# A change to a kernel

A Trainium2 kernel in raw Bass for eight cores. Each change is traced through the code before it is run; then its result is given, and at the end why.

## The inputs

From the reference program:

~~~python
D_MODEL = 1024
BATCH = 4
SEQ = 4096
DEPTH = 1
MEM_LEN = 256
EPS = 1e-6
CONV_WIDTH = CONV_HEADS = None
CONV_K = 3
CONV_GROUPS = 8
CONV_DIM = D_MODEL
GM_HEADS = 8
GM_HEAD_DIM = D_MODEL // GM_HEADS
GM_DIM = GM_HEADS * GM_HEAD_DIM
CHUNK = 128
MIX_DIM = CONV_DIM + GM_DIM
IN_DIM = 4 * CONV_DIM + 3 * GM_DIM
X_HEADS = 4
X_HEAD_DIM = D_MODEL // X_HEADS
kernel_name = "hybrid_shortconv_gmlp_memxattn_block"
def setup_inputs(seed: int = 0) -> dict:
    key = jax.random.key(seed)
    ks = jax.random.split(key, 20)
    f32 = jnp.float32
    L = DEPTH
    nrm = lambda k, shape, scale: jax.random.normal(k, shape, f32) * scale
    return {
        "x": nrm(ks[0], (BATCH, SEQ, D_MODEL), 1.0),
        "mem": nrm(ks[1], (BATCH, MEM_LEN, D_MODEL), 1.0),
        "norm_mix_g": 1.0 + nrm(ks[2], (L, D_MODEL), 0.02),
        "w_in": nrm(ks[3], (L, D_MODEL, IN_DIM), D_MODEL ** -0.5),
        "conv_w": nrm(ks[4], (L, CONV_K, CONV_DIM), CONV_K ** -0.5),
        "gm_ln_g": 1.0 + nrm(ks[5], (L, GM_DIM), 0.02),
        "gm_ln_b": nrm(ks[6], (L, GM_DIM), 0.02),
        "gm_ws": nrm(ks[7], (L, GM_HEADS, CHUNK, CHUNK), 0.5 * CHUNK ** -0.5),
        "gm_bs": 1.0 + nrm(ks[8], (L, GM_HEADS, CHUNK), 0.02),
        "w_out": nrm(ks[9], (L, MIX_DIM, D_MODEL), MIX_DIM ** -0.5),
        "norm_x_g": 1.0 + nrm(ks[10], (L, D_MODEL), 0.02),
        "norm_mem_g": 1.0 + nrm(ks[11], (L, D_MODEL), 0.02),
        "w_q": nrm(ks[12], (L, D_MODEL, D_MODEL), D_MODEL ** -0.5),
        "w_kv": nrm(ks[13], (L, D_MODEL, 2 * D_MODEL), D_MODEL ** -0.5),
        "w_xo": nrm(ks[14], (L, D_MODEL, D_MODEL), D_MODEL ** -0.5),
        "norm_final_g": 1.0 + nrm(ks[15], (D_MODEL,), 0.02),
    }
~~~

## The kernel

This version passes the check below. Parts that the changes do not touch are left out, as marked.

~~~python
import numpy as np
from contextlib import ExitStack
import concourse.bass as bass
import concourse.mybir as mybir
from concourse.bass_utils import run_bass_kernel_spmd
F32 = mybir.dt.float32
BF16 = mybir.dt.bfloat16
AF = mybir.ActivationFunctionType
ALU = mybir.AluOpType
EPS = 1e-6
NCORES = 8
TOK = 2048
NT = 16
D = 1024
NSLOT = 7
PF = 3
NXS = 13
STAGE = list(range(5, 16)) + [1, 2]
NX1 = 4
NS2 = 3
REGB = 35200
W_EL = 8192
class Arena:
    def __init__(self, base_ap, nelem):
        self.base = base_ap
        self.n = nelem
        self.off = 0
    def alloc(self, free_shape, dtype):
        n = int(np.prod(free_shape))
        nb = n * (2 if dtype == F32 else 1)
        nb = (nb + 15) // 16 * 16
        assert self.off + nb <= self.n, ("arena overflow", self.off, nb, self.n)
        ap = self.base[:, self.off:self.off + nb]
        self.off += nb
        if dtype == F32:
            ap = ap.bitcast(F32)
        ap = ap[:, 0:n]
        if len(free_shape) == 2:
            ap = ap.rearrange("p (a b) -> p a b", a=free_shape[0])
        elif len(free_shape) == 3:
            ap = ap.rearrange("p (a b c) -> p a b c", a=free_shape[0], b=free_shape[1])
        elif len(free_shape) == 4:
            ap = ap.rearrange("p (a b c d) -> p a b c d", a=free_shape[0], b=free_shape[1], c=free_shape[2])
        return ap
GROUPS = [(kind, j, tg) for tg in range(2) for j in range(2) for kind in ("gc", "xa")]
GROUPS += [(kind, 2, tg) for tg in range(2) for kind in ("gc", "xa")]
GROUPS += [(kind, j, tg) for tg in (2, 3) for j in range(3) for kind in ("gc", "xa")]
GROUPS += [(kind, j, tg) for j in range(3) for tg in range(4) for kind in ("za", "gb")]
for _j in range(3, 8):
    if _j == 4:
        GROUPS += [(kind, c, 0) for kind in ("k", "vt") for c in range(8)]
    GROUPS += [(kind, _j, tg) for tg in range(4) for kind in ("gc", "xa")]
    GROUPS += [(kind, _j, tg) for tg in range(4) for kind in ("za", "gb")]
FOLD = [("M", k, hp) for k in range(8) for hp in range(2)] + [("O", c, cg) for c in range(8) for cg in range(2)]
def zb_groups(j):
    return [g for tg in range(4) for g in (("zb", j, tg), FOLD[4 * j + tg])]
def v_groups(i):
    return [("v", i, tt) for tt in range(4)]
def u_groups(i):
    return [("u", 4 * (i // 4) + hh, i % 4) for hh in range(4)]
for _j in range(7):
    GROUPS += zb_groups(_j)
GROUPS += v_groups(0) + zb_groups(7) + v_groups(1)
for _i in range(6):
    GROUPS += u_groups(_i) + v_groups(_i + 2)
GROUPS += u_groups(6) + u_groups(7)
GNO = {g: n for n, g in enumerate(GROUPS)}
KNO = {}
for _k in ("gc", "xa", "za", "gb", "zb", "v", "u", "k", "vt", "M", "O"):
    for _n, _g in enumerate([g for g in GROUPS if g[0] == _k]):
        KNO[_g] = _n + 1
BLOCKS = [(kind, j) for j in range(3) for kind in ("gc", "xa")]
BLOCKS += [(kind, j) for j in range(3) for kind in ("za", "gb")]
for _j in range(3, 8):
    BLOCKS += [("gc", _j), ("xa", _j), ("za", _j), ("gb", _j)]
BLOCKS += [("zb", j) for j in range(8)]
BLOCKS += [("u", j) for j in range(8)]
BNO = {b: n for n, b in enumerate(BLOCKS)}
COL = {"gb": 0, "gc": 1024, "xa": 2048, "za": 3072, "u": 4096, "zb": 5120}
NORM = list(range(16)) + [17, 18]
NPOS = {i: n + 1 for n, i in enumerate(NORM)}
ON_ACT = [1, 2, 5, 9, 13]
ON_DVE = [i for i in NORM if i not in ON_ACT]
def build_program():
    nc = bass.Bass("TRN2", target_bir_lowering=False)
    def din(name, shape):
        return nc.dram_tensor(name, list(shape), F32, kind="ExternalInput").ap()
    x_d = din("x", [TOK, D])
    xh_d = din("xh", [128, 16])
    mem_d = din("mem", [256, D])
    w_in_d = din("w_in", [48 * 128, D])
    w_v_d = din("w_v", [D, D])
    w_out_d = din("w_out", [2048, D])
    w_qt_d = din("w_qt", [D, D])
    w_kv_d = din("w_kv", [D, 2048])
    w_xo_d = din("w_xo", [D, D])
# ... lines 97 to 108 left out
    out_d = nc.dram_tensor("out", [TOK, D], F32, kind="ExternalOutput").ap()
# ... lines 110 to 114 left out
    with ExitStack() as es:
        def sb(name, shape, dt):
            return es.enter_context(nc.sbuf_tensor("sb_" + name, list(shape), dt))
        def sem(name):
            return es.enter_context(nc.semaphore("s_" + name))
        regA = sb("regA", [128, 16400], BF16)
        mixT = sb("mixT", [128, 16, 2048], BF16)
        wout = sb("wout", [128, 16, 1024], BF16)
        kT = sb("kT", [128, 8, 256], BF16)
# ... lines 124 to 131 left out
        mhalf = sb("mhalf", [128, 4], F32)
        regB = sb("regB", [128, REGB], BF16)
        psf = [es.enter_context(nc.psum_tensor("ps%d" % b, [128, 512], F32)) for b in range(8)]
        psT = {b: psf[b][:, :].bitcast(BF16) for b in range(4, 8)}
        hT = regA[:, 0:16400].rearrange("p (k n) -> p k n", k=8)
        wkv = wout[:, :, :].rearrange("p j n -> p (j n)").rearrange("p (k n) -> p k n", k=8)
        wqt = wout[:, 0:8, :]
        wxo = wout[:, 8:16, :]
        wv = [wout[:, 4 * cg:4 * cg + 4, :].rearrange("p j n -> p (j n)").rearrange("p (k n) -> p k n", k=8)
              for cg in range(2)]
        vo = regB[:, 0:W_EL].rearrange("p (k n) -> p k n", k=8)
        ar = Arena(regB, REGB)
        ybuf = ar.alloc([2, 2050], BF16)
        gcs = ar.alloc([2, 512], BF16)
        gch = ar.alloc([16], BF16)
        ccv = ar.alloc([2, 512], BF16)
        gbc = ar.alloc([2, 512], BF16)
        gbs = ar.alloc([2, 512], BF16)
        mT = ar.alloc([8, 256], BF16)
        assert ar.off >= W_EL, ar.off
        x1_off = ar.off
        hn = ar.alloc([4, 1024], BF16)
        sqj = ar.alloc([2, 1024], BF16)
        gmixb = ar.alloc([1024], F32)
        wsb = ar.alloc([8, 128], BF16)
        trilb = ar.alloc([128], BF16)
        late_end = ar.off
        wblk = ar.alloc([NSLOT, 8, 128], BF16)
        gv0 = ar.alloc([4, 512], BF16)
        nmr = ar.alloc([2, 16], F32)
        spt = ar.alloc([2, 512], BF16)
        gub = ar.alloc([2, 512], BF16)
        stt = ar.alloc([2, 16, 6], F32)
        mvv = ar.alloc([2, 16, 2], F32)
        rs4 = ar.alloc([2, 16], F32)
        tm4 = ar.alloc([2, 16], F32)
        ngm = ar.alloc([2, 16], F32)
        epsb = ar.alloc([1], F32)
        gmix8 = ar.alloc([8], F32)
        xh = ar.alloc([8, 2], F32)
        sqh = ar.alloc([8, 2], F32)
        xhg = ar.alloc([8, 2], F32)
        hsum = ar.alloc([2], F32)
        hroot = ar.alloc([2], F32)
        hrs = ar.alloc([2], F32)
        ss = ar.alloc([19], F32)
        rs = ar.alloc([19], F32)
        tms = ar.alloc([19], F32)
        Rb = ar.alloc([8, 128], F32)
        WcT = ar.alloc([8, 128], BF16)
        gv = [gv0, kT[:, :, :].rearrange("p c m -> p (c m)").rearrange("p (a b) -> p a b", a=4)]
        grow = Rb.rearrange("p h s -> p (h s)")
        ident32 = WcT.rearrange("p h t -> p (h t)").bitcast(F32)[:, 0:128]
        ones32 = wsb.rearrange("p h s -> p (h s)").bitcast(F32)[:, 0:128]
        ar.off = x1_off
        km = ar.alloc([8, 1024], BF16)
        assert ar.off <= late_end, (ar.off, late_end)
        ar = Arena(regA, 16400)
        x1 = ar.alloc([NX1, 1024], F32)
        gfin = ar.alloc([1024], F32)
        x1b = ar.alloc([2, 1024], BF16)
        x1T = ar.alloc([2, 8, 128], BF16)
        sq2 = ar.alloc([1024], BF16)
        ar = Arena(regB, late_end + NSLOT * 1024)
        ar.off = late_end
        Pb = ar.alloc([2, 1024], BF16)
        PT = ar.alloc([2, 8, 128], BF16)
        ssa = ar.alloc([NS2], F32)
        ssb = ar.alloc([NS2], F32)
        tma = ar.alloc([NS2], F32)
        tmb = ar.alloc([NS2], F32)
        rsa = ar.alloc([NS2], F32)
        rsb = ar.alloc([NS2], F32)
        smx = ar.alloc([2, 4], F32)
        nmx = ar.alloc([2, 4], F32)
        den = ar.alloc([2, 4], F32)
        rden = ar.alloc([2, 4], F32)
        def xst(i):
            return mixT[:, STAGE[i % NXS if i < 16 else i - 14], :].bitcast(F32)
        def yrow(j):
            if j == 2:
                return mixT[:, 3:5, :].rearrange("p j n -> p (j n)")[:, 0:2050]
            return ybuf[:, j % 2, :]
        def haloat(j):
            return 4 * j if j < 3 else 0
        def tbank(i):
            return psT[4 + i % 4]
        def dst_of(i):
            if i < 16:
                return hT, 2 + i * 128, 0, 128
            return mT, (i - 17) * 128, 0, 128
        s_ident, s_grow, s_gmem, s_gx = sem("ident"), sem("grow"), sem("gmem"), sem("gx")
        s_convw, s_lng, s_lnb, s_bsb = sem("convw"), sem("lng"), sem("lnb"), sem("bsb")
        s_wsb, s_tril, s_gfin = sem("wsb"), sem("tril"), sem("gfin")
        s_x = {i: sem("x%d" % i) for i in NORM}
        s_wb = [sem("wb%d" % n) for n in range(NSLOT)]
        s_wkv = [sem("wkv%d" % n) for n in range(4)]
        s_wout = [sem("wout%d" % n) for n in range(4)]
        s_wqt, s_wxo = sem("wqt"), sem("wxo")
        s_wv = [sem("wv%d" % n) for n in range(2)]
        s_x1 = [sem("x1_%d" % n) for n in range(NX1)]
        s_st = [sem("st%d" % n) for n in range(NX1)]
        s_xh, s_gmix8 = sem("xh"), sem("gmix8")
        s_const, s_idb, s_gp, s_gmixb = sem("const"), sem("idb"), sem("gp"), sem("gmixb")
        s_sd, s_rsm = sem("sd"), sem("rsm")
        s_hq, s_hs, s_hm, s_hd = sem("hq"), sem("hs"), sem("hm"), sem("hd")
        s_hr, s_hg, s_hh = sem("hr"), sem("hg"), sem("hh")
        s_sq, s_tms, s_rs, s_hn, s_T = sem("sq"), sem("tms"), sem("rs"), sem("hn"), sem("T")
        s_hTa, s_hTd = sem("hTa"), sem("hTd")
        s_mm = sem("mm")
        s_of = {k: sem("ev_" + k) for k in ("gc", "xa", "za", "gb", "zb", "v", "u", "k", "vt", "M", "O")}
        s_halo, s_gch, s_yh = sem("halo"), sem("gch"), sem("yh")
        s_cv, s_gbc, s_a = sem("cv"), sem("gbc"), sem("a")
        s_wsm, s_wsT, s_wct, s_wsum, s_rb = sem("wsm"), sem("wsT"), sem("wct"), sem("wsum"), sem("rb")
        s_st4, s_mv, s_t4, s_r4, s_p4, s_n4 = sem("st4"), sem("mv"), sem("t4"), sem("r4"), sem("p4"), sem("n4")
        s_ab, s_sp, s_spt, s_bu, s_b = sem("ab"), sem("sp"), sem("spt"), sem("bu"), sem("b")
        s_s1, s_xa1, s_sqa, s_tma, s_rsa = sem("s1"), sem("xa1"), sem("sqa"), sem("tma"), sem("rsa")
        s_xb, s_nT, s_tb, s_sc, s_mx, s_nb = sem("xb"), sem("nT"), sem("tb"), sem("sc"), sem("mx"), sem("nb")
        s_E, s_rd, s_P, s_PT, s_pt, s_xo = sem("E"), sem("rd"), sem("P"), sem("PT"), sem("pt"), sem("xo")
        s_dx, s_dp = [sem("dx0"), sem("dx1")], [sem("dp0"), sem("dp1")]
        s_xa2, s_sqb, s_tmb, s_rsb, s_fin = sem("xa2"), sem("sqb"), sem("tmb"), sem("rsb"), sem("fin")
        def back_of(i):
            return (s_hTa, ON_ACT.index(i) + 1) if i in ON_ACT else (s_hTd, ON_DVE.index(i) + 1)
        def n_act(upto):
            return len([i for i in ON_ACT if i in upto])
        def n_dve(upto):
            return len([i for i in ON_DVE if i in upto])
        def ringno(j, tg):
            return 4 * j + tg
        def pairno(j, tg):
            return KNO["gc", j, tg] - 1
        def haloes(j):
            return max(1, j - 1)
        def head(m):
            return 4 * (m // 16) + m % 4, m // 4 % 4
        S1B, SCB, OUTB, XTB, PTB = (6, 7), (0, 1), (2, 3), 4, 5
        SPB = (3, 4, 5)
        def pe_transpose(e, i):
            e.wait_ge(s_hn, NPOS[i])
            before = [t for t in NORM[:NPOS[i] - 1] if t % 4 == i % 4]
            if before:
                gone, val = back_of(before[-1])
                e.wait_ge(gone, val)
            pT = tbank(i)
            for kc in range(8):
                ins = e.transpose(out=pT[:, kc * 128:(kc + 1) * 128], in_=hn[:, i % 4, kc * 128:(kc + 1) * 128],
                                  identity=ident[:])
            ins.then_inc(s_T, 1)
        def pe_bank(e, g):
            n = GNO[g]
            if n >= 3:
                was = GROUPS[n - 3]
                e.wait_ge(s_of[was[0]], KNO[was])
            return psf[n % 3]
        def pe_group(e, kind, j, tg):
            bi = BNO[kind, j]
            slot = bi % NSLOT
            if tg == 0:
                e.wait_ge(s_wb[slot], 16 * (bi // NSLOT + 1))
            ps = pe_bank(e, (kind, j, tg))
            for k in range(8):
                ins = e.matmul(out=ps[:, :], lhsT=wblk[:, slot, k, :], rhs=hT[:, k, 2 + tg * 512:2 + (tg + 1) * 512],
                               start=(k == 0), stop=(k == 7))
            ins.then_inc(s_mm, 1)
        def pe_piece(e, kind, j, tg, tt):
            bi = BNO[kind, j]
            slot = bi % NSLOT
            if tt == 0:
                if tg == 0:
                    e.wait_ge(s_wb[slot], 16 * (bi // NSLOT + 1))
                pe_bank(e, (kind, j, tg))
            there, val = back_of(4 * tg + tt)
            e.wait_ge(there, val)
            ps = psf[GNO[kind, j, tg] % 3]
            lo = 2 + (4 * tg + tt) * 128
            for k in range(8):
                ins = e.matmul(out=ps[:, tt * 128:(tt + 1) * 128], lhsT=wblk[:, slot, k, :], rhs=hT[:, k, lo:lo + 128],
                               start=(k == 0), stop=(k == 7))
            if tt == 3:
                ins.then_inc(s_mm, 1)
        def pe_hsum(e):
            e.wait_ge(s_const, 4)
            e.wait_ge(s_hs, 1)
            e.matmul(out=psf[3][:, 16:18], lhsT=ones32, rhs=hsum[:], start=True, stop=True).then_inc(s_hm, 1)
        def pe_halo(e, j):
            if j == 0:
                e.wait_ge(s_hh, 1)
            if j >= 3:
                e.wait_ge(s_gch, haloes(j - 1))
            c = haloat(j)
            for kind, off in (("gc", c), ("xa", c + 2)):
                slot = BNO[kind, j] % NSLOT
                for k in range(8):
                    ins = e.matmul(out=psf[3][:, off:off + 2], lhsT=wblk[:, slot, k, :], rhs=hT[:, k, 0:2],
                                   start=(k == 0), stop=(k == 7))
            if j >= 2:
                ins.then_inc(s_halo, 1)
        def pe_kv(e):
            e.wait_ge(s_hTd, len(ON_DVE))
            for n in range(16):
                kind, c = ("k", n) if n < 8 else ("vt", n - 8)
                if n % 4 == 0:
                    e.wait_ge(s_wkv[n // 4], 16)
                ps = pe_bank(e, (kind, c, 0))
                for k in range(8):
                    ins = e.matmul(out=ps[:, 0:256], lhsT=wkv[:, k, n * 128:(n + 1) * 128], rhs=mT[:, k, :],
                                   start=(k == 0), stop=(k == 7))
                ins.then_inc(s_mm, 1)
        def pe_fold(e, g):
            kind, a, b = g
            ps = pe_bank(e, g)
            if kind == "M":
                if (a, b) == (0, 0):
                    e.wait_ge(s_wqt, 16)
                    e.wait_ge(s_of["k"], 8)
                for hh in range(2):
                    h = 2 * b + hh
                    for kk in range(2):
                        ins = e.matmul(out=ps[:, hh * 256:(hh + 1) * 256], lhsT=wqt[:, 2 * h + kk, a * 128:(a + 1) * 128],
                                       rhs=kT[:, 2 * h + kk, :], start=(kk == 0), stop=(kk == 1))
            else:
                if (a, b) == (0, 0):
                    e.wait_ge(s_wxo, 16)
                    e.wait_ge(s_of["vt"], 8)
                h, mt = divmod(a, 2)
                for kk in range(2):
                    ins = e.matmul(out=ps[:, :], lhsT=vT[:, 2 * h + kk, mt * 128:(mt + 1) * 128],
                                   rhs=wxo[:, 2 * h + kk, b * 512:(b + 1) * 512], start=(kk == 0), stop=(kk == 1))
            ins.then_inc(s_mm, 1)
        def pe_v(e, i):
            cg, tg = divmod(i, 4)
            if tg == 0:
                e.wait_ge(s_wv[cg], 16)
            for tt in range(4):
                ps = pe_bank(e, ("v", i, tt))
                lo = 2 + (4 * tg + tt) * 128
                for k in range(8):
                    ins = e.matmul(out=ps[:, :], lhsT=hT[:, k, lo:lo + 128], rhs=wv[cg][:, k, :],
                                   start=(k == 0), stop=(k == 7))
                ins.then_inc(s_mm, 1)
        def pe_sp(e, m):
            i, hh = divmod(m, 4)
            j, tg = head(m)
            e.wait_ge(s_ab, 16 * i + 12 + hh + 1)
            if m == 0:
                e.wait_ge(s_rb, 8)
            if m >= 3:
                e.wait_ge(s_spt, m - 2)
            for ck in range(4):
                ins = e.matmul(out=psf[SPB[m % 3]][:, ck * 128:(ck + 1) * 128],
                               lhsT=gv[i % 2][:, ck, hh * 128:(hh + 1) * 128], rhs=WcT[:, j, :], start=True, stop=True)
            ins.then_inc(s_sp, 1)
        def pe_s1(e, t, cg):
            if t >= 1:
                e.wait_ge(s_xa1, 2 * (t - 1) + cg + 1)
            if t % 4 == 0 and cg == 0:
                e.wait_ge(s_b, 4 * (4 + t // 4) + 4)
            for n, jc in enumerate((8, 9, 10, 11, 12, 13, 14, 15, 0, 1, 2, 3, 4, 5, 6, 7)):
                if t == 0 and cg == 0 and jc % 4 == 0:
                    e.wait_ge(s_wout[jc // 4], 16)
                ins = e.matmul(out=psf[S1B[cg]][:, :], lhsT=mixT[:, jc, t * 128:(t + 1) * 128],
                               rhs=wout[:, jc, cg * 512:(cg + 1) * 512], start=(n == 0), stop=(n == 15))
            ins.then_inc(s_s1, 1)
        def pe_xT(e, t):
            e.wait_ge(s_xb, t + 1)
            e.wait_ge(s_spt, 32)
            for kc in range(8):
                ins = e.transpose(out=psT[4][:, kc * 128:(kc + 1) * 128], in_=x1b[:, t % 2, kc * 128:(kc + 1) * 128],
                                  identity=ident[:])
            ins.then_inc(s_nT, 1)
        def pe_scores(e, t, b):
# ... lines 403 to 406 left out
            if t == 0:
                e.wait_ge(s_of["u"], 32)
                e.wait_ge(s_of["v"], 32)
            else:
                e.wait_ge(s_E, 4 * (t - 1) + 2 * b + 2)
            for k in range(8):
# ... lines 413 to 415 left out
        def pe_PT(e, t):
            e.wait_ge(s_P, 4 * t + 4)
            if t == 15:
                e.wait_ge(s_pt, 1)
            for c in range(8):
                ins = e.transpose(out=psT[5][:, c * 128:(c + 1) * 128], in_=Pb[:, t % 2, c * 128:(c + 1) * 128],
                                  identity=ident[:])
            ins.then_inc(s_PT, 1)
        def pe_out(e, t, cg):
            if cg == 0 and t < 14:
                e.wait_ge(s_dp[t % 2], 16 * (t // 2 + 1))
            if cg == 0 and t >= 14:
                e.wait_ge(s_pt, t - 13)
            if t >= 1:
                e.wait_ge(s_xa2, 2 * (t - 1) + cg + 1)
            for c in range(8):
                ins = e.matmul(out=psf[OUTB[cg]][:, :], lhsT=PT[:, t % 2, c, :], rhs=vo[:, c, cg * 512:(cg + 1) * 512],
                               start=(c == 0), stop=(c == 7))
            ins.then_inc(s_xo, 1)
# ... lines 435 to 579 left out
        def act_square(e, i):
            n = NPOS[i]
            e.wait_ge(s_x[i], 16)
            if n >= 3:
                e.wait_ge(s_sq, n - 1)
            e.activation(out=sqj[:, n % 2, :], in_=xst(i), func=AF.Square,
                         accum_out=ss[:, n - 1:n]).then_inc(s_sq, 1)
            if i < 16:
                e.wait_ge(s_sq, n + 1)
                e.activation(out=tms[:, n - 1:n], in_=ss[:, n - 1:n], func=AF.Sqrt, scale=1.0 / D,
                             bias=epsb[:, :]).then_inc(s_sd, 1)
        def act_hsquare(e):
            e.wait_ge(s_xh, 16)
            e.activation(out=sqh, in_=xh, func=AF.Square).then_inc(s_hq, 1)
        def act_hroot(e):
            e.wait_ge(s_hm, 1)
            e.activation(out=hroot[:], in_=psf[3][:, 16:18], func=AF.Sqrt, scale=1.0 / D,
                         bias=epsb[:, :]).then_inc(s_hd, 1)
        def act_back(e, i):
            dst, lo, src, n = dst_of(i)
            e.wait_ge(s_T, NPOS[i])
            pv = tbank(i).rearrange("p (k t) -> p k t", k=8)
            e.activation(out=dst[:, :, lo:lo + n], in_=pv[:, :, src:src + n], func=AF.Copy).then_inc(s_hTa, 1)
        def act_evict(e, g, out, func, width=512):
            n = GNO[g]
            e.wait_ge(s_mm, n + 1)
            e.activation(out=out, in_=psf[n % 3][:, 0:width], func=func).then_inc(s_of[g[0]], 1)
        def act_gc(e, j, tg):
            s = pairno(j, tg)
            if s >= 2:
                e.wait_ge(s_of["xa"], s - 1)
            act_evict(e, ("gc", j, tg), gcs[:, s % 2, :], AF.Copy)
        def act_halo(e, j):
            e.wait_ge(s_halo, haloes(j))
            if j >= 3:
                e.wait_ge(s_yh, j)
            n = 12 if j < 3 else 4
            e.activation(out=gch[:, 0:n], in_=psf[3][:, 0:n], func=AF.Copy).then_inc(s_gch, 1)
        def act_gb(e, j, tg):
            s = ringno(j, tg)
            if s >= 2:
                e.wait_ge(s_gbc, s - 1)
            act_evict(e, ("gb", j, tg), gbs[:, tg % 2, :], AF.Copy)
        def act_v(e, i, tt):
            if i >= 2 and tt == 0:
                e.wait_ge(s_sp, 4 * (i - 2) + 4)
            act_evict(e, ("v", i, tt), gv[i % 2][:, tt, :], AF.Gelu_apprx_tanh)
        def act_u(e, m):
            if m >= 2:
                e.wait_ge(s_bu, m - 1)
            act_evict(e, ("u",) + head(m), gub[:, m % 2, :], AF.Gelu_apprx_tanh)
        def act_norm(e, i, lo, hi):
            for q in range(lo, hi):
                tt, hh = divmod(q, 4)
                if q == lo or q == 8:
                    e.wait_ge(s_n4, 2 * i + q // 8 + 1)
                piece = gv[i % 2][:, tt, hh * 128:(hh + 1) * 128]
                e.activation(out=piece, in_=piece, func=AF.Identity, scale=rs4[:, i % 2, q:q + 1],
                             bias=nmr[:, i % 2, q:q + 1]).then_inc(s_ab, 1)
        def act_sqa(e, t):
            e.wait_ge(s_xa1, 2 * t + 2)
            if t == 15:
                e.wait_ge(s_sqa, t)
            elif t >= 3:
                e.wait_ge(s_sqb, t - 2)
            elif t > 0:
                e.wait_ge(s_sqa, t)
            e.activation(out=sq2, in_=x1[:, t % NX1, :], func=AF.Square,
                         accum_out=ssa[:, t % NS2:t % NS2 + 1]).then_inc(s_sqa, 1)
        def act_sqb(e, t):
            e.wait_ge(s_xa2, 2 * t + 2)
            e.wait_ge(s_sqa, t + 3 if t < 12 else NT)
            if t > 12:
                e.wait_ge(s_sqb, t)
            e.activation(out=sq2, in_=x1[:, t % NX1, :], func=AF.Square,
                         accum_out=ssb[:, t % NS2:t % NS2 + 1]).then_inc(s_sqb, 1)
        def act_exp(e, t):
            for h in range(4):
                if h % 2 == 0:
                    e.wait_ge(s_nb, 2 * t + h // 2 + 1)
                if t >= 2 and h == 0:
                    e.wait_ge(s_dp[t % 2], 16 * (t // 2))
                e.activation(out=Pb[:, t % 2, h * 256:(h + 1) * 256],
                             in_=psf[SCB[h // 2]][:, (h % 2) * 256:(h % 2 + 1) * 256], func=AF.Exp,
                             scale=rsa[:, t % NS2:t % NS2 + 1], bias=nmx[:, t % 2, h:h + 1],
                             accum_out=den[:, t % 2, h:h + 1]).then_inc(s_E, 1)
        def act_PT(e, t):
            e.wait_ge(s_PT, t - 13)
            e.wait_ge(s_xo, 2 * (t - 1))
            e.activation(out=PT[:, t % 2, :, :].rearrange("p c t -> p (c t)"), in_=psT[5][:, :],
                         func=AF.Copy).then_inc(s_pt, 1)
# ... lines 671 to 686 left out
        def act_prog(e):
            e.wait_ge(s_const, 4)
            e.activation(out=sqj[:, 1, 0:1], in_=epsb[:, :], func=AF.Sqrt).then_inc(s_sq, 1)
            e.wait_ge(s_sq, 1)
        def act_main(e):
# ... lines 692 to 724 left out
            for j in range(3):
                act_gc(e, j, 3)
            e.wait_ge(s_hn, n_act(range(16)) + n_dve(range(16)))
            e.wait_ge(s_sq, 17)
            for j in range(3):
                for tg in range(4):
                    act_evict(e, ("za", j, tg), mixT[:, j, tg * 512:(tg + 1) * 512], AF.Silu)
                    act_gb(e, j, tg)
                if j == 0:
                    act_square(e, 17)
                    act_square(e, 18)
            for j in range(3, 8):
# ... lines 737 to 745 left out
                if j == 3:
                    e.wait_ge(s_cv, 36)
                    e.wait_ge(s_hn, len(NORM))
                    e.wait_ge(s_sq, len(NORM) + 1)
                if j == 4:
                    e.wait_ge(s_wsT, 1)
                    e.activation(out=WcT.rearrange("p h t -> p (h t)"), in_=psT[4][:, :], func=AF.Copy).then_inc(s_wct, 1)
                for tg in range(4):
                    act_evict(e, ("za", j, tg), mixT[:, j, tg * 512:(tg + 1) * 512], AF.Silu)
                    act_gb(e, j, tg)
            for j in range(8):
# ... lines 757 to 759 left out
                for tg in range(4):
                    act_evict(e, ("zb", j, tg), mixT[:, 8 + j, tg * 512:(tg + 1) * 512], AF.Silu)
                    if j == 7:
                        act_norm(e, 0, 2 * tg, 2 * tg + 2)
# ... lines 764 to 783 left out
        def dve_hn(e, i):
            n = NPOS[i]
            if n == 1:
                e.wait_ge(s_gmixb, 2)
            before = [t for t in NORM[:n - 1] if t % 4 == i % 4]
            if i < 16:
# ... lines 790 to 792 left out
                if before:
                    e.wait_ge(s_T, NPOS[before[-1]])
                ins = e.scalar_tensor_tensor(out=hn[:, i % 4, :], in0=xst(i), scalar=rs[:, n - 1:n], in1=gmixb,
                                             op0=ALU.mult, op1=ALU.mult)
            else:
                e.wait_ge(s_rsm, i - 16)
                e.wait_ge(s_T, NPOS[before[-1]])
                ins = e.tensor_scalar(out=hn[:, i % 4, :], in0=xst(i), scalar1=rs[:, n - 1:n], scalar2=None, op0=ALU.mult)
            ins.then_inc(s_hn, 1)
        def dve_hsum(e):
            e.wait_ge(s_gmix8, 16)
            e.wait_ge(s_hq, 1)
            e.tensor_tensor(out=xhg, in0=xh, in1=gmix8[:, :].unsqueeze(2).broadcast_to([128, 8, 2]),
                            op=ALU.mult).then_inc(s_hg, 1)
            e.tensor_reduce(out=hsum[:], in_=sqh.rearrange("p k t -> p t k"), op=ALU.add,
                            axis=mybir.AxisListType.X).then_inc(s_hs, 1)
        def dve_hnorm(e):
            e.wait_ge(s_hd, 1)
            e.reciprocal(out=hrs[:], in_=hroot[:]).then_inc(s_hr, 1)
            e.wait_ge(s_hr, 1)
            e.wait_ge(s_hg, 1)
            e.tensor_tensor(out=hT[:, :, 0:2], in0=xhg, in1=hrs[:, :].unsqueeze(1).broadcast_to([128, 8, 2]),
                            op=ALU.mult).then_inc(s_hh, 1)
        def dve_back(e, i):
            dst, lo, src, n = dst_of(i)
            e.wait_ge(s_T, NPOS[i])
            pv = tbank(i).rearrange("p (k t) -> p k t", k=8)
            if i < 16:
                ins = e.tensor_copy(out=dst[:, :, lo:lo + n], in_=pv[:, :, src:src + n])
            else:
                ins = e.tensor_tensor(out=dst[:, :, lo:lo + n], in0=pv[:, :, src:src + n],
                                      in1=gmem[:, :].unsqueeze(2).broadcast_to([128, 8, n]), op=ALU.mult)
            ins.then_inc(s_hTd, 1)
        def dve_y(e, j, tg):
            n = GNO["xa", j, tg]
            s = pairno(j, tg)
            e.wait_ge(s_of["gc"], s + 1)
            e.wait_ge(s_mm, n + 1)
            if j >= 3 and tg == 0:
                e.wait_ge(s_cv, 12 * (j - 1))
            e.tensor_tensor(out=yrow(j)[:, 2 + tg * 512:2 + (tg + 1) * 512], in0=psf[n % 3][:, :],
                            in1=gcs[:, s % 2, :], op=ALU.mult).then_inc(s_of["xa"], 1)
        def dve_yh(e, j):
            e.wait_ge(s_gch, haloes(j))
            c = haloat(j)
            e.tensor_tensor(out=yrow(j)[:, 0:2], in0=gch[:, c:c + 2], in1=gch[:, c + 2:c + 4], op=ALU.mult).then_inc(s_yh, 1)
# ... lines 839 to 860 left out
        def dve_fold(e, g):
# ... lines 862 to 868 left out
            if kind == "M":
                ins = e.tensor_scalar(out=km[:, a, b * 512:(b + 1) * 512], in0=psf[n % 3][:, :], scalar1=gx[:, a:a + 1],
                                      scalar2=None, op0=ALU.mult)
            else:
                ins = e.tensor_copy(out=vo[:, a, b * 512:(b + 1) * 512], in_=psf[n % 3][:, :])
            ins.then_inc(s_of[kind], 1)
        def dve_sp(e, m):
            j, tg = head(m)
            mix = mixT[:, 8 + j, tg * 512:(tg + 1) * 512]
            e.wait_ge(s_sp, m + 1)
            if m >= 2:
# ... lines 880 to 887 left out
        def dve_stats(e, i, tt):
            par = i % 2
            e.wait_ge(s_of["v"], 4 * i + tt + 1)
            if i >= 2 and tt == 0:
                e.wait_ge(s_mv, 16 * (i - 1))
                e.wait_ge(s_n4, 2 * (i - 1))
            for hh in range(4):
                e.bn_stats(out=stt[:, par, 4 * tt + hh, :],
                           in_=gv[par][:, tt, hh * 128:(hh + 1) * 128]).then_inc(s_st4, 1)
            e.wait_ge(s_st4, 16 * i + 4 * tt + 4)
            for hh in range(4):
                e.bn_aggr(out=mvv[:, par, 4 * tt + hh, :], in_=stt[:, par, 4 * tt + hh, :]).then_inc(s_mv, 1)
        def dve_add1(e, t, cg):
            if cg == 0:
                e.wait_ge(s_x1[t % NX1], 16 * (t // NX1 + 1))
            e.wait_ge(s_s1, 2 * t + cg + 1)
            e.tensor_tensor(out=x1[:, t % NX1, cg * 512:(cg + 1) * 512], in0=psf[S1B[cg]][:, :],
                            in1=x1[:, t % NX1, cg * 512:(cg + 1) * 512], op=ALU.add).then_inc(s_xa1, 1)
        def dve_cast(e, t):
            e.wait_ge(s_xa1, 2 * t + 2)
            if t >= 2:
                e.wait_ge(s_dx[t % 2], 16 * (t // 2))
            e.tensor_copy(out=x1b[:, t % 2, :], in_=x1[:, t % NX1, :]).then_inc(s_xb, 1)
        def dve_xT(e, t):
            e.wait_ge(s_nT, 1)
            e.wait_ge(s_sc, 2 * (t - 1))
            e.tensor_copy(out=x1T[:, t % 2, :, :].rearrange("p k t -> p (k t)"), in_=psT[4][:, :]).then_inc(s_tb, 1)
        def dve_max(e, t, b):
            e.wait_ge(s_sc, 2 * t + b + 1)
            e.tensor_reduce(out=smx[:, t % 2, 2 * b:2 * b + 2],
                            in_=psf[SCB[b]][:, :].rearrange("p (h m) -> p h m", h=2), op=ALU.max,
                            axis=mybir.AxisListType.X).then_inc(s_mx, 1)
            e.wait_ge(s_mx, 2 * t + b + 1)
            if b == 0:
                e.wait_ge(s_rsa, t + 1)
            e.tensor_scalar(out=nmx[:, t % 2, 2 * b:2 * b + 2], in0=smx[:, t % 2, 2 * b:2 * b + 2],
                            scalar1=rsa[:, t % NS2:t % NS2 + 1], scalar2=-1.0, op0=ALU.mult,
                            op1=ALU.mult).then_inc(s_nb, 1)
        def dve_share(e, t):
            for b in range(2):
                e.wait_ge(s_E, 4 * t + 2 * b + 2)
                e.reciprocal(out=rden[:, t % 2, 2 * b:2 * b + 2], in_=den[:, t % 2, 2 * b:2 * b + 2]).then_inc(s_rd, 1)
                e.wait_ge(s_rd, 2 * t + b + 1)
                for h in (2 * b, 2 * b + 1):
                    e.tensor_scalar(out=Pb[:, t % 2, h * 256:(h + 1) * 256], in0=Pb[:, t % 2, h * 256:(h + 1) * 256],
                                    scalar1=rden[:, t % 2, h:h + 1], scalar2=None, op0=ALU.mult).then_inc(s_P, 1)
        def dve_add2(e, t, cg):
            e.wait_ge(s_xo, 2 * t + cg + 1)
            e.tensor_tensor(out=x1[:, t % NX1, cg * 512:(cg + 1) * 512], in0=psf[OUTB[cg]][:, :],
                            in1=x1[:, t % NX1, cg * 512:(cg + 1) * 512], op=ALU.add).then_inc(s_xa2, 1)
        def dve_fin(e, t):
            if t == 0:
                e.wait_ge(s_gfin, 16)
            e.wait_ge(s_rsb, t + 1)
            e.scalar_tensor_tensor(out=x1[:, t % NX1, :], in0=x1[:, t % NX1, :], scalar=rsb[:, t % NS2:t % NS2 + 1],
                                   in1=gfin, op0=ALU.mult, op1=ALU.mult).then_inc(s_fin, 1)
# ... lines 944 to 1071 left out
                    for tt in range(4):
                        dve_stats(e, i + 2, tt)
            dve_attention(e)
        def pool_rs(e, i):
            n = NPOS[i]
            e.wait_ge(s_sq, n + 1)
            e.tensor_scalar(out=tms[:, n - 1:n], in0=ss[:, n - 1:n], scalar1=1.0 / D, scalar2=EPS, op0=ALU.mult,
                            op1=ALU.add).then_inc(s_tms, 1)
            e.wait_ge(s_tms, i - 16)
            e.tensor_tensor(out=rs[:, n - 1:n], in0=tms[:, n - 1:n], in1=mhalf[:, 0:1], op=ALU.pow).then_inc(s_rsm, 1)
        def pool_blocks(e, lo, hi):
            for bi in range(lo, min(hi, len(BLOCKS))):
                slot = bi % NSLOT
                if bi >= NSLOT:
                    kind, j = BLOCKS[bi - NSLOT]
                    last = GNO[kind, j, 3] + 1
                    if kind in ("gc", "xa") and j < 3:
                        e.wait_ge(s_halo, 1)
                    e.wait_ge(s_mm, last)
                kind, j = BLOCKS[bi]
                col = COL[kind] + j * 128
                e.dma_start(out=wblk[:, slot, :, :],
                            in_=w_in_d[col:col + 128, :].rearrange("p (k n) -> p k n", k=8)).then_inc(s_wb[slot], 16)
        def pool_mix(e, j, tg):
            s = ringno(j, tg)
            mix = mixT[:, j, tg * 512:(tg + 1) * 512]
            e.wait_ge(s_gbc, s + 1)
            e.wait_ge(s_of["za"], s + 1)
            e.tensor_tensor(out=mix, in0=mix, in1=gbc[:, tg % 2, :], op=ALU.mult).then_inc(s_a, 1)
        def pool_stats(e, i, half):
            par = i % 2
            lo, hi = 8 * half, 8 * half + 8
            e.wait_ge(s_mv, 16 * i + hi)
            if i >= 2:
                e.wait_ge(s_ab, 16 * (i - 2) + hi)
            e.tensor_scalar(out=tm4[:, par, lo:hi], in0=mvv[:, par, lo:hi, 1], scalar1=EPS, scalar2=None,
                            op0=ALU.add).then_inc(s_t4, 1)
            e.tensor_scalar(out=ngm[:, par, lo:hi], in0=mvv[:, par, lo:hi, 0], scalar1=-1.0, scalar2=None,
                            op0=ALU.mult).then_inc(s_p4, 1)
            e.wait_ge(s_t4, 2 * i + half + 1)
            e.tensor_tensor(out=rs4[:, par, lo:hi], in0=tm4[:, par, lo:hi],
                            in1=mhalf[:, 0:1].broadcast_to([128, 8]), op=ALU.pow).then_inc(s_r4, 1)
            e.wait_ge(s_r4, 2 * i + half + 1)
            e.wait_ge(s_p4, 2 * i + half + 1)
            e.tensor_tensor(out=nmr[:, par, lo:hi], in0=ngm[:, par, lo:hi], in1=rs4[:, par, lo:hi],
                            op=ALU.mult).then_inc(s_n4, 1)
        def pool_u(e, m):
            j, tg = head(m)
            mix = mixT[:, 8 + j, tg * 512:(tg + 1) * 512]
            e.wait_ge(s_of["u"], m + 1)
            e.tensor_tensor(out=mix, in0=mix, in1=gub[:, m % 2, :], op=ALU.mult).then_inc(s_bu, 1)
        def pool_wout(e, g):
            e.dma_start(out=wout[:, 4 * g:4 * g + 4, :], in_=w_out_v[:, 4 * g:4 * g + 4, :]).then_inc(s_wout[g], 16)
        def pool_rsa(e, t):
            sl = t % NS2
            e.wait_ge(s_sqa, t + 1)
            if t >= 3:
                e.wait_ge(s_E, 4 * (t - 2))
            e.tensor_scalar(out=tma[:, sl:sl + 1], in0=ssa[:, sl:sl + 1], scalar1=256.0 / D, scalar2=256.0 * EPS,
                            op0=ALU.mult, op1=ALU.add).then_inc(s_tma, 1)
            e.wait_ge(s_tma, t + 1)
            e.tensor_tensor(out=rsa[:, sl:sl + 1], in0=tma[:, sl:sl + 1], in1=mhalf[:, 0:1],
                            op=ALU.pow).then_inc(s_rsa, 1)
        def pool_rsb(e, t):
            sl = t % NS2
            e.wait_ge(s_sqb, t + 1)
            if t >= 3:
                e.wait_ge(s_fin, t - 2)
            e.tensor_scalar(out=tmb[:, sl:sl + 1], in0=ssb[:, sl:sl + 1], scalar1=1.0 / D, scalar2=EPS, op0=ALU.mult,
                            op1=ALU.add).then_inc(s_tmb, 1)
            e.wait_ge(s_tmb, t + 1)
            e.tensor_tensor(out=rsb[:, sl:sl + 1], in0=tmb[:, sl:sl + 1], in1=mhalf[:, 0:1],
                            op=ALU.pow).then_inc(s_rsb, 1)
        def pool_prog(e):
            e.memset(mhalf[:], -0.5).then_inc(s_const, 1)
            e.memset(onesb[:], 1.0).then_inc(s_const, 1)
            e.memset(ones32, 1.0).then_inc(s_const, 1)
            e.memset(epsb, EPS).then_inc(s_const, 1)
            for bi, i in ((0, 0), (1, 1), (2, 2), (3, 3), (4, 6), (5, 7), (6, 10)):
                e.wait_ge(s_x[i], 16)
                pool_blocks(e, bi, bi + 1)
            e.wait_ge(s_const, 4)
            loaded = 7
            bi = 6
            for gi, (j, half) in enumerate([(j, 1) for j in range(3)] + [(j, half) for j in range(3, 8) for half in range(2)]):
                pool_blocks(e, loaded, bi + 2 + PF)
                loaded = max(loaded, min(bi + 2 + PF, len(BLOCKS)))
                if 1 <= gi <= 4:
                    cg = gi - 1
                    e.dma_start(out=wkv[:, :, cg * 512:(cg + 1) * 512],
                                in_=w_kv_v[:, :, cg * 512:(cg + 1) * 512]).then_inc(s_wkv[cg], 16)
                if gi == 1:
                    e.wait_ge(s_hh, 1)
                    e.dma_start(out=wsb.rearrange("p h s -> p (h s)"), in_=ws_d).then_inc(s_wsb, 16)
                    e.dma_start(out=trilb, in_=tril_d).then_inc(s_tril, 16)
                if (j, half) == (5, 0):
                    e.wait_ge(s_mm, GNO["vt", 7, 0] + 1)
                    e.dma_start(out=wqt, in_=w_qt_v).then_inc(s_wqt, 16)
                if (j, half) == (6, 0):
                    e.dma_start(out=wxo, in_=w_xo_v).then_inc(s_wxo, 16)
                if half == 1:
                    for tg in range(4):
                        pool_mix(e, j, tg)
                if gi == 0:
                    pool_rs(e, 17)
                    pool_rs(e, 18)
                bi += 2
            for j in range(8):
                pool_blocks(e, loaded, bi + 1 + PF)
                loaded = max(loaded, min(bi + 1 + PF, len(BLOCKS)))
                if j == 4:
                    e.wait_ge(s_mm, GNO["M", 7, 1] + 1)
                    for cg in range(2):
                        e.dma_start(out=wv[cg], in_=w_v_v[:, :, cg * 512:(cg + 1) * 512]).then_inc(s_wv[cg], 16)
                bi += 1
            pool_stats(e, 0, 0)
            pool_stats(e, 0, 1)
            pool_blocks(e, loaded, len(BLOCKS) - 1)
            e.wait_ge(s_mm, GNO[FOLD[-1]] + 1)
            pool_wout(e, 2)
            pool_wout(e, 3)
            pool_stats(e, 1, 0)
            pool_stats(e, 1, 1)
            for i in range(8):
                for hh in range(4):
                    pool_u(e, 4 * i + hh)
                if i == 2:
                    e.wait_ge(s_mm, GNO["v", 3, 3] + 1)
                    pool_wout(e, 0)
                if i == 3:
                    pool_blocks(e, len(BLOCKS) - 1, len(BLOCKS))
                if i < 6:
                    pool_stats(e, i + 2, 0)
                    pool_stats(e, i + 2, 1)
                if i == 5:
                    e.wait_ge(s_mm, GNO["v", 7, 3] + 1)
                    pool_wout(e, 1)
            for n in range(NT - 1):
                if n >= 3:
                    pool_rsb(e, n - 3)
                pool_rsa(e, n)
            pool_rsa(e, 15)
            for t in range(12, NT):
                pool_rsb(e, t)
        def sp_x(e, i):
            if i < 16:
                if i >= 4:
                    e.wait_ge(s_x[i - 2 if i < 8 else i - 3], 16)
                if i >= NXS:
                    e.wait_ge(s_hn, NPOS[i - NXS])
                e.dma_start(out=xst(i), in_=x_d[i * 128:(i + 1) * 128, :]).then_inc(s_x[i], 16)
            else:
                e.wait_ge(s_hn, NPOS[i - 14])
                e.dma_start(out=xst(i), in_=mem_d[(i - 17) * 128:(i - 16) * 128, :]).then_inc(s_x[i], 16)
        def sp_x1(e, t):
            xl = t % NX1
            if t >= NX1:
                e.wait_ge(s_st[xl], 16 * (t // NX1))
            e.dma_start(out=x1[:, xl, :], in_=x_d[t * 128:(t + 1) * 128, :]).then_inc(s_x1[xl], 16)
        def sp_store(e, t):
            xl = t % NX1
            e.wait_ge(s_fin, t + 1)
            e.dma_start(out=out_d[t * 128:(t + 1) * 128, :], in_=x1[:, xl, :]).then_inc(s_st[xl], 16)
        def sp_xT(e, t):
            e.wait_ge(s_xb, t + 1)
            if t >= 2:
                e.wait_ge(s_sc, 2 * (t - 1))
            e.dma_start_transpose(out=x1T[:, t % 2, :, :], in_=x1b[:, t % 2, :]).then_inc(s_dx[t % 2], 16)
        def sp_PT(e, t):
            e.wait_ge(s_P, 4 * t + 4)
            if t >= 2:
                e.wait_ge(s_xo, 2 * (t - 1))
            e.dma_start_transpose(out=PT[:, t % 2, :, :], in_=Pb[:, t % 2, :]).then_inc(s_dp[t % 2], 16)
        def sp_prog(e):
            e.dma_start(out=grow[0:1, :], in_=gmix_d).then_inc(s_grow, 16)
            e.dma_start(out=ident32, in_=ident_d).then_inc(s_ident, 16)
            for i in range(4):
                sp_x(e, i)
            e.dma_start(out=xh.rearrange("p k t -> p (k t)"), in_=xh_d).then_inc(s_xh, 16)
            e.dma_start(out=gmix8[:], in_=gmix8_d).then_inc(s_gmix8, 16)
            for i in range(4, 16):
                sp_x(e, i)
            e.dma_start(out=convw[:], in_=convw_d).then_inc(s_convw, 16)
            e.dma_start(out=gmem[:], in_=gmem_d).then_inc(s_gmem, 16)
            for i in (17, 18):
                sp_x(e, i)
            e.dma_start(out=gx[:], in_=gx_d).then_inc(s_gx, 16)
            e.dma_start(out=lng[:], in_=lng_d).then_inc(s_lng, 16)
            e.dma_start(out=lnb[:], in_=lnb_d).then_inc(s_lnb, 16)
            e.dma_start(out=Rb.rearrange("p h s -> p (h s)"), in_=bsb_d).then_inc(s_bsb, 16)
            e.wait_ge(s_mm, len(GROUPS))
            for t in range(2):
                sp_x1(e, t)
            e.dma_start(out=gfin, in_=gfin_d).then_inc(s_gfin, 16)
            for t in range(2, NX1):
                sp_x1(e, t)
            for n in range(NT):
                if 2 <= n:
                    sp_PT(e, n - 2)
                if n >= 3:
                    sp_store(e, n - 3)
                if n < NT - 1:
                    sp_xT(e, n)
                if 3 <= n < NT - 1:
                    sp_x1(e, n + 1)
            for t in range(NT - 3, NT):
                sp_store(e, t)
            for xl in range(NX1):
                e.wait_ge(s_st[xl], 16 * (NT // NX1))
        with nc.Block() as block:
            @block.tensor
            def _(e):
                pe_prog(e)
            @block.scalar
            def _(e):
                act_prog(e)
                act_main(e)
            @block.vector
            def _(e):
                dve_prog(e)
            @block.gpsimd
            def _(e):
                pool_prog(e)
            @block.sync
            def _(e):
                sp_prog(e)
    return nc
_CACHE = {}
def _prep_inputs(inp):
    f = lambda a: np.ascontiguousarray(np.asarray(a, dtype=np.float32))
    x = f(inp["x"])
    mem = f(inp["mem"])
    vec8 = lambda v: f(np.asarray(v, dtype=np.float32).reshape(8, 128).T)
    common = {
        "w_in": f(np.concatenate([np.asarray(inp["w_in"][0], dtype=np.float32)[:, :5120],
                                  np.asarray(inp["w_in"][0], dtype=np.float32)[:, 6144:]], axis=1)
                  .reshape(8, 128, 48, 128).transpose(2, 1, 0, 3).reshape(48 * 128, D)),
        "w_v": f(np.asarray(inp["w_in"][0], dtype=np.float32)[:, 5120:6144]),
        "w_out": f(inp["w_out"][0]),
        "w_qt": f(np.asarray(inp["w_q"][0], dtype=np.float32).T),
        "w_kv": f(inp["w_kv"][0]),
        "w_xo": f(inp["w_xo"][0]),
        "gx": vec8(inp["norm_x_g"][0]),
        "gmem": vec8(inp["norm_mem_g"][0]),
        "gfin": f(np.broadcast_to(np.asarray(inp["norm_final_g"], dtype=np.float32)[None, :], (128, D))),
        "gmix": f(np.asarray(inp["norm_mix_g"][0], dtype=np.float32)[None, :]),
        "gmix8": vec8(inp["norm_mix_g"][0]),
        "convw": f(np.asarray(inp["conv_w"][0], dtype=np.float32).reshape(3, 8, 128).transpose(2, 1, 0).reshape(128, 24)),
        "lng": vec8(inp["gm_ln_g"][0]),
        "lnb": vec8(inp["gm_ln_b"][0]),
        "ws": f(np.asarray(inp["gm_ws"][0], dtype=np.float32).transpose(1, 0, 2).reshape(128, 1024)),
        "bsb": f(np.broadcast_to(np.asarray(inp["gm_bs"][0], dtype=np.float32).reshape(1, 1024), (128, 1024))),
        "tril": f(np.tril(np.ones((128, 128), dtype=np.float32))),
        "ident": f(np.eye(128, dtype=np.float32)),
    }
    in_maps = []
    for c in range(NCORES):
        b, half = divmod(c, 2)
        xs = x[b, half * TOK:(half + 1) * TOK]
# ... lines 1331 to 1337 left out
        in_maps.append(m)
    return in_maps
def kernel(**inputs):
    in_maps = _prep_inputs(inputs)
    if "nc" not in _CACHE:
        _CACHE["nc"] = build_program()
    nc = _CACHE["nc"]
    res = run_bass_kernel_spmd(nc, in_maps, core_ids=list(range(NCORES)))
    out = np.empty((4, 4096, D), dtype=np.float32)
    for c in range(NCORES):
        b, half = divmod(c, 2)
        out[b, half * TOK:(half + 1) * TOK] = np.asarray(res.results[c]["out"], dtype=np.float32)
    return out
~~~

## The check

Each version is built for the chip and then run in the instruction-level simulator with its race detector on. The run must end, and the outputs must be finite and agree with the reference within bounds. A version can fail by a data race, a semaphore race, a deadlock, NaN or inf, wrong values, a read of memory that it has not written, or a refusal by the build. The simulator fills memory that was never written with NaN and refuses most reads of bytes that still belong to an earlier tile. The race detector takes semaphore waits and drains, with what follows from them, as order. Queue order serves between TensorE's matmuls and transposes, except in the row-tile case below; on another engine it does not order a compute instruction's write after an earlier compute instruction's read, whatever the distance. It also counts as data races, when nothing orders them, two engines on one PSUM bank and 32-partition quadrant, reads included; two matmuls from different row tiles of one tiling mode into one bank and quadrant; and two Pool instructions in which different Q7 cores both read or both write the same 16 partitions, the cores being counted from each operand's start partition. A wait on an engine's compute instruction covers its earlier compute instructions. Most reads of SBUF or PSUM bytes last written under another tensor's name are refused, padding included.

## Change 1, to the kernel above

~~~diff
--- before.py
+++ after.py
@@ -14,8 +14,10 @@
 D = 1024
 NSLOT = 7
 PF = 3
-NXS = 13
-STAGE = list(range(5, 16)) + [1, 2]
+NXS = 10
+STAGE = list(range(5, 15))
+NCAST = 4
+WSTAGE = [0, 1, 2, 15]
 NX1 = 4
 NS2 = 3
 REGB = 35200
@@ -207,7 +209,7 @@
         den = ar.alloc([2, 4], F32)
         rden = ar.alloc([2, 4], F32)
         def xst(i):
-            return mixT[:, STAGE[i % NXS if i < 16 else i - 14], :].bitcast(F32)
+            return mixT[:, STAGE[i % NXS if i < 16 else i - 11], :].bitcast(F32)
         def yrow(j):
             if j == 2:
                 return mixT[:, 3:5, :].rearrange("p j n -> p (j n)")[:, 0:2050]
@@ -225,6 +227,7 @@
         s_wsb, s_tril, s_gfin = sem("wsb"), sem("tril"), sem("gfin")
         s_x = {i: sem("x%d" % i) for i in NORM}
         s_wb = [sem("wb%d" % n) for n in range(NSLOT)]
+        s_wf, s_wc = [sem("wf%d" % n) for n in range(NCAST)], sem("wc")
         s_wkv = [sem("wkv%d" % n) for n in range(4)]
         s_wout = [sem("wout%d" % n) for n in range(4)]
         s_wqt, s_wxo = sem("wqt"), sem("wxo")
@@ -258,6 +261,11 @@
             return len([i for i in ON_DVE if i in upto])
         def ringno(j, tg):
             return 4 * j + tg
+        def weights_of(bi):
+            slot = bi % NSLOT
+            return (s_wc, bi + 1) if bi < NCAST else (s_wb[slot], 16 * (bi // NSLOT + (0 if slot < NCAST else 1)))
+        def wst(n):
+            return mixT[:, WSTAGE[n], :].bitcast(F32)
         def pairno(j, tg):
             return KNO["gc", j, tg] - 1
         def haloes(j):
@@ -287,7 +295,8 @@
             bi = BNO[kind, j]
             slot = bi % NSLOT
             if tg == 0:
-                e.wait_ge(s_wb[slot], 16 * (bi // NSLOT + 1))
+                landed, val = weights_of(bi)
+                e.wait_ge(landed, val)
             ps = pe_bank(e, (kind, j, tg))
             for k in range(8):
                 ins = e.matmul(out=ps[:, :], lhsT=wblk[:, slot, k, :], rhs=hT[:, k, 2 + tg * 512:2 + (tg + 1) * 512],
@@ -298,7 +307,8 @@
             slot = bi % NSLOT
             if tt == 0:
                 if tg == 0:
-                    e.wait_ge(s_wb[slot], 16 * (bi // NSLOT + 1))
+                    landed, val = weights_of(bi)
+                    e.wait_ge(landed, val)
                 pe_bank(e, (kind, j, tg))
             there, val = back_of(4 * tg + tt)
             e.wait_ge(there, val)
@@ -1147,7 +1157,10 @@
             e.memset(onesb[:], 1.0).then_inc(s_const, 1)
             e.memset(ones32, 1.0).then_inc(s_const, 1)
             e.memset(epsb, EPS).then_inc(s_const, 1)
-            for bi, i in ((0, 0), (1, 1), (2, 2), (3, 3), (4, 6), (5, 7), (6, 10)):
+            for n in range(NCAST):
+                e.wait_ge(s_wf[n], 16)
+                e.tensor_copy(out=wblk[:, n, :, :].rearrange("p k n -> p (k n)"), in_=wst(n)).then_inc(s_wc, 1)
+            for bi, i in ((4, 6), (5, 7), (6, 10)):
                 e.wait_ge(s_x[i], 16)
                 pool_blocks(e, bi, bi + 1)
             e.wait_ge(s_const, 4)
@@ -1215,14 +1228,18 @@
                 pool_rsb(e, t)
         def sp_x(e, i):
             if i < 16:
-                if i >= 4:
-                    e.wait_ge(s_x[i - 2 if i < 8 else i - 3], 16)
+                if i >= 8:
+                    e.wait_ge(s_x[i - 3], 16)
                 if i >= NXS:
                     e.wait_ge(s_hn, NPOS[i - NXS])
                 e.dma_start(out=xst(i), in_=x_d[i * 128:(i + 1) * 128, :]).then_inc(s_x[i], 16)
             else:
-                e.wait_ge(s_hn, NPOS[i - 14])
+                e.wait_ge(s_hn, NPOS[i - 11])
                 e.dma_start(out=xst(i), in_=mem_d[(i - 17) * 128:(i - 16) * 128, :]).then_inc(s_x[i], 16)
+        def sp_w(e, n):
+            kind, j = BLOCKS[n]
+            col = COL[kind] + j * 128
+            e.dma_start(out=wst(n), in_=w_in_d[col:col + 128, :]).then_inc(s_wf[n], 16)
         def sp_x1(e, t):
             xl = t % NX1
             if t >= NX1:
@@ -1247,9 +1264,15 @@
             e.dma_start(out=ident32, in_=ident_d).then_inc(s_ident, 16)
             for i in range(4):
                 sp_x(e, i)
+            sp_w(e, 0)
+            sp_w(e, 1)
             e.dma_start(out=xh.rearrange("p k t -> p (k t)"), in_=xh_d).then_inc(s_xh, 16)
             e.dma_start(out=gmix8[:], in_=gmix8_d).then_inc(s_gmix8, 16)
-            for i in range(4, 16):
+            sp_x(e, 4)
+            sp_w(e, 2)
+            sp_x(e, 5)
+            sp_w(e, 3)
+            for i in range(6, 16):
                 sp_x(e, i)
             e.dma_start(out=convw[:], in_=convw_d).then_inc(s_convw, 16)
             e.dma_start(out=gmem[:], in_=gmem_d).then_inc(s_gmem, 16)
~~~

### Trace

1. The diff in order.
 - Constants: `NXS` 13 to 10, `STAGE` = rows 5 to 14 of `mixT`; new `NCAST = 4`, `WSTAGE = [0, 1, 2, 15]`.
 - `xst`: the memory tiles use index `i - 11`.
 - Semaphores `s_wf` (four) and `s_wc`.
 - `weights_of` and `wst`.
 - `pe_group` and `pe_piece`: the weight wait goes through `weights_of`.
 - `pool_prog`: four `tensor_copy` casts replace the DMAs of blocks 0 to 3.
 - `sp_x`: throttle and slot waits; new `sp_w`.
 - `sp_prog`: `sp_w` 0 to 3 among the x loads.

2. Staging slots. Tiles 0 to 9 take `STAGE[0..9]`, rows 5 to 14. Tile 10 takes row 5 and tile 15 row 10. Tile 17 takes `STAGE[6]`, row 11, and tile 18 `STAGE[7]`, row 12; the last x tiles there are 6 and 7. The waits are `s_hn >= NPOS[i - NXS]`, so tile 10 waits for 1 and tile 15 for 6, and `NPOS[i - 11]`, so 7 for tile 17 and 8 for tile 18. Index and wait name the same tiles.

3. Does the `s_hn` wait also cover ACT's read of the old tile in `act_square`? `dve_hn` scales by `rs[:, n - 1:n]`, which derives from `ss` and `tms`, whose Sqrt waits for the Square by `s_sq`. The step from `s_sd` to `rs` is in the left-out part of `dve_hn`. That chain is not changed by the diff, and the distance of the ring only decides which tile is named.

4. Later writers of the rows. ACT writes `za` j=0..2 into rows 0 to 2 after `e.wait_ge(s_hn, ...)` with 16. Rows 11 and 12 are written by `zb` j=3 and j=4, which follow `e.wait_ge(s_hn, len(NORM))` at j == 3. Rows 5 to 7 are `za` j=5..7, also after it. `yrow(2)` uses rows 3 and 4, which neither list has. No overlap.

5. Weight staging rows 0, 1, 2 and 15. Writers in the printed lines: `sp_w`, `act_evict` of `za` 0 to 2, `pool_mix`, and `zb` 7. Does an ACT write of row 0 meet Pool's read of `wst(0)`? GROUPS begins gc0, xa0, gc1, xa1 at tg 0, and these wait for `s_wc` 1, 2, 3, 4. The first `za` group stands much later on PE, and `act_evict` waits `s_mm, n + 1`. Thus cast, `s_wc`, PE, `s_mm`, ACT: ordered. Row 15 follows the same chain with `s_wc` 4. Another early use of row 0 could stand only in left-out lines; none is printed.

6. Loads and casts. `sp_w(0)`: BLOCKS[0] is (gc, 0), col 1024, 128 rows of 1024 fp32, into `mixT[:, 0, :].bitcast(F32)`, 2048 bf16 = 1024 fp32. No cast takes place in the DMA, which suits the SP queue; the Trainium skill's DMA page ties a casting DMA to GpSimd only. BLOCKS[1] is (xa, 0), col 2048; BLOCKS[2] col 1152; BLOCKS[3] col 2176. The same slices were loaded by `pool_blocks`, with p on rows and (k n) flat, and the copy's output is `wblk[:, n]` flattened as (k n). The orders agree.

7. Pool `tensor_copy` fp32 to bf16: SBUF to SBUF, 128 partitions from 0, shapes [128, 1024] on both sides. GpSimd has `tensor_copy` and touches no PSUM here. Every core keeps its own 16 partitions. The neighbours are memsets of `mhalf`, `onesb`, `ones32`, `epsb`, all outside `wblk` and `mixT`. The casts write four different slots.

8. Do the counts in `weights_of` match? bi=0..3 give `s_wc` 1..4; Pool alone increments it, in order. bi=4: slot 4, `16 * (0 + 1)` = 16, first DMA. bi=7: slot 0, `16 * (1 + 0)` = 16, now the first DMA on `s_wb[0]`. bi=14: 32, the second. bi=11: slot 4, 32, second. bi=47: slot 5, `16 * 7` = 112; its blocks 5, 12, ..., 47 are seven. bi=45: slot 3, `16 * 6` = 96; blocks 10 to 45 are six. All exact. Other waits on `s_wb` could stand only in left-out `pe_prog`; the two printed users are both changed.

9. Slot reuse: block 7 into slot 0 waits for `s_halo` and `s_mm` of ("gc", 0, 3). Those matmuls come behind the PE wait on `s_wc`, so the DMA write is after the cast's write as well as the reads. `pe_halo` has no weight wait of its own; blocks 0 to 5 were waited for by the first group of each, assuming it comes behind them, a position in left-out `pe_prog` the diff does not move.

10. Could the new order deadlock? SP issues x0 to x3, w0, w1, `xh`, `gmix8`, x4, w2, x5, w3, x6, x7 with no wait at all (`if i >= 8` only). So all four `s_wf` arrive unconditionally and Pool passes the casts. Tiles 8 and 9 wait only for x5 and x6. Tile 10 waits for x7 and hn(0), which needs `s_gmixb` and tile 0's statistics, inputs issued early. Tile 15 waits for hn(5), tile 5 being loaded freely; its `hn` slot needs the transpose of tile 1. Pool waits at block 6 for x10; block 6 is (za, 0), needed after all gc and xa groups of j<3. Blocks 4 and 5 wait for x6 and x7 only. If DVE or ACT puts tg 0 work before hn(5), that work needs blocks 0 to 3, already cast. Tile 17 waits for hn(6), before the memory tiles are wanted. No cycle appears.

11. Removed waits: the throttle for tiles 4 to 7 guarded no buffer, since those tiles use fresh rows 9 to 12. The dropped `s_x[0..3]` waits on Pool only paced the weight loads.

12. Space: no allocation grows. Named semaphores come to about 138 plus 5, below the 256 on the core, of which some are reserved. Each `s_wf` meets one DMA with one wait at 16, so no increment is ambiguous.

13. Weighing: every printed chain closes. The riskiest new access is Pool's read of rows 0 to 2 and 15, closed against `act_evict` by the waits on `s_wc` in `pe_piece` and `pe_group` and then `s_mm`. The residue is an early use of row 0 or of `s_wb` in left-out lines. The forecast is a pass.

Verdict before the run: it passes the check (chance of passing: 88 in 100).

### Result

The version passed the check. It also gave the right result on a Trainium2 chip.

## Why change 1 passed

A near version failed with a data race:

~~~text
RaceCondition: Single-core race (core 0)
WRITE(sb_mixT) without proper synchronization with prior op WRITE(sb_mixT) that updates s_x13 to 16, but this WRITE only waited on s_x13 >= 0. Both are SDMA packets (numbered per (queue, engine) ring, over the whole run, in the order their producers registered them): prior is packets on HWDGE queue of SP (qSPDynamicHW) engines 0,1,2,3,4,5,6,7,8,9,10,11,12,13,14,15 (#21 on engine 0); current is packets on HWDGE queue of SP (qSPDynamicHW) engines 0,1,2,3,4,5,6,7,8,9,10,11,12,13,14,15 (#26 on engine 0): same ring (engine 0), but no packet from #21 up to (not including) #26 carries DMB or WB, and  [cut]
[cut]
~~~

From that version to this one:

~~~diff
--- before.py
+++ after.py
@@ -210,5 +210,5 @@
         rden = ar.alloc([2, 4], F32)
         def xst(i):
-            return mixT[:, STAGE[i % NXS if i < 16 else i - 14], :].bitcast(F32)
+            return mixT[:, STAGE[i % NXS if i < 16 else i - 11], :].bitcast(F32)
         def yrow(j):
             if j == 2:
@@ -1235,5 +1235,5 @@
                 e.dma_start(out=xst(i), in_=x_d[i * 128:(i + 1) * 128, :]).then_inc(s_x[i], 16)
             else:
-                e.wait_ge(s_hn, NPOS[i - 14])
+                e.wait_ge(s_hn, NPOS[i - 11])
                 e.dma_start(out=xst(i), in_=mem_d[(i - 17) * 128:(i - 16) * 128, :]).then_inc(s_x[i], 16)
         def sp_w(e, n):
~~~

The tightest place is the reuse of the x ring by the memory tiles. With `NXS = 10`, x tiles 10 to 15 sit in `STAGE[0..5]`, so only `STAGE[6..9]` hold no second x tile. `xst` with `i - 11` puts tiles 17 and 18 into `STAGE[6]` and `STAGE[7]`, rows 11 and 12, whose only earlier occupants are tiles 6 and 7. `e.wait_ge(s_hn, NPOS[i - 11])` waits for 7 and 8, the counts of exactly those tiles.

The near version kept `i - 14`. Tile 17 then went to `STAGE[3]`, row 8, which tile 13 had taken over from tile 3. Its wait, `NPOS[3]` = 4, speaks of tile 3 and had already been passed by tile 15's wait for 6. No SP wait names `s_x[13]`; tile 15's is for `s_x[12]`. The message says just that: the prior write updates `s_x13`, waited on only `>= 0`. Its #21 and #26 fit x13, then x14, x15, `convw`, `gmem`, then tile 17.

Rule, from the message and the Trainium skill's DMA page, which agree: sharing a ring does not order two DMA writes. With `NXS` 13, `i - 14` was right, since slots 3 and 4 held only tiles 3 and 4.

The trace in hindsight. The forecast was right. Step 2 decided it: it worked out rows 11 and 12, named tiles 6 and 7 as the last x tiles there, and matched both to the waits 7 and 8. It did not work out what the old `i - 14` would do on the shorter ring.

Step 5 is false in "Writers in the printed lines: `sp_w`, `act_evict` of `za` 0 to 2, `pool_mix`, and `zb` 7": `pool_u` also writes `mixT[:, 8 + j, ...]`, row 15 for j = 7. It waits on `s_of["u"]`, far behind the cast, so the conclusion stands.

Steps 3, 5, 8 and 9 rested partly on left-out lines: step 3 on those of `dve_hn`, steps 8 and 9 on those of `pe_prog`, and step 5 on any that might use row 0 early. The passing result settles those doubts for the check, and the chip run gave the right result.

To carry over. When a staging ring is shortened, recompute for every later tenant which tile last held its slot, and check that the wait names that tile; two DMA writes issued on one queue are not ordered by it.
